# A change to a kernel

A Trainium2 kernel in raw Bass. Each change is traced through the code before it is run; then its result is given, and at the end why.

## The inputs

From the reference program:

~~~python
D_MODEL = 1024
BATCH = 1
SEQ = 256
DEPTH = 1
N_DIFF_HEADS = 4
DIFF_HEAD_DIM = 64
DIFF_V_DIM = 2 * DIFF_HEAD_DIM
DIFF_WIDTH = N_DIFF_HEADS * DIFF_V_DIM
N_MLSTM_HEADS = 4
MLSTM_QK_DIM = 64
MLSTM_V_DIM = 128
MLSTM_WIDTH = N_MLSTM_HEADS * MLSTM_V_DIM
MIX_WIDTH = DIFF_WIDTH + MLSTM_WIDTH
CONV_WIDTH = 4
CHUNK = 64
Q_BLOCK = 128
D_FF = 4 * D_MODEL
ROPE_THETA = 10000.0
EPS = 1e-6
IN_SIZES = (
    N_DIFF_HEADS * 2 * DIFF_HEAD_DIM,
    N_DIFF_HEADS * 2 * DIFF_HEAD_DIM,
    DIFF_WIDTH,
    N_MLSTM_HEADS * MLSTM_QK_DIM,
    N_MLSTM_HEADS * MLSTM_QK_DIM,
    MLSTM_WIDTH,
    MLSTM_WIDTH,
    N_MLSTM_HEADS,
    N_MLSTM_HEADS,
)
IN_WIDTH = sum(IN_SIZES)
IN_OFFSETS = tuple(int(o) for o in np.cumsum(IN_SIZES)[:-1])
CONV_CH = 2 * N_MLSTM_HEADS * MLSTM_QK_DIM
DEPTH_2 = 2
N_HEADS = 16
HEAD_DIM = D_MODEL // N_HEADS
ROPE_DIM = HEAD_DIM // 4
ROPE_THETA_2 = 500000.0
ATTN_SCALE = HEAD_DIM ** -0.5
N_DIL = len(DILATED_PAIRS)
BAND_BLOCK = 128
def setup_inputs(seed=0):
    out = dict(first_inputs(seed))
    for name, value in second_inputs(seed + 1).items():
        if name != "x":
            out[name + "_2"] = value
    return out
def setup_inputs(seed=0):
    import zlib
    import numpy as np
    out = dict(_drawn_inputs(seed))
    spreads = {}
    factors = {'conv_b': 5.146,
     'b_igate': 8.0,
     'lambda_q2': 5.863,
     'lambda_k2': 8.0,
     'a_q_norm_2': 5.524,
     'a_k_norm_2': 6.022,
     'b_q_norm_2': 7.272,
     'b_k_norm_2': 7.165,
     'ffn_conv_b_2': 8.0,
     'lambda_q1': 8.0,
     'lambda_k1': 8.0}
    for name, (base, spread) in spreads.items():
        noise = np.random.default_rng([zlib.crc32(name.encode()), seed]).standard_normal(out[name].shape)
        drawn = base * np.exp(spread * noise) if base else spread * noise
        out[name] = __import__('jax').numpy.asarray(drawn.astype(out[name].dtype))
    for name, factor in factors.items():
        out[name] = (out[name] * factor).astype(out[name].dtype)
    return out
~~~

## The kernel

This version passes the check below. Parts that the changes do not touch are left out, as marked.

~~~python
from contextlib import ExitStack, contextmanager
import numpy as np
import concourse.bass as bass
import concourse.mybir as mybir
F32 = mybir.dt.float32
F32R = mybir.dt.float32r
ALU = mybir.AluOpType
ACT = mybir.ActivationFunctionType
AX = mybir.AxisListType
P = 128
S = 256
TOK = S // P
D = 1024
KT = D // P
HD = 64
# ... lines 16 to 21 left out
VD = 128
# ... lines 23 to 27 left out
ROT = 16
# ... lines 29 to 32 left out
HP = P // 2
# ... lines 34 to 37 left out
def constant_tables():
# ... lines 39 to 42 left out
    src = np.arange(P)
# ... lines 44 to 55 left out
    for qt in range(TOK):
        mask_a[:, qt, 0:S] = allowed(0, token_at[qt * P:(qt + 1) * P][:, None], token_at[None, :])
        for half in range(2):
            own = token_at[qt * P + half * HP:qt * P + (half + 1) * HP]
# ... lines 60 to 63 left out
    row, col = np.arange(P)[:, None], np.arange(P)[None, :]
# ... lines 65 to 69 left out
        both = np.stack([np.cos(ang), np.sin(ang)])
# ... lines 71 to 73 left out
        both = rope(500000.0, ROT, tokens).transpose(0, 2, 1, 3)
# ... lines 75 to 90 left out
class Plan:
    def __init__(self, stages):
        self.stage, tally, self.nq = {}, {}, 0
        for s in stages:
            s.base = dict(tally)
            s.q0 = self.nq
            per = dict(s.counts)
# ... lines 98 to 115 left out
    def at(self, s, key, k, i=0):
        per = s.per.get(key, 0) if s.trips > 1 else 0
        v = s.base.get(key, 0) + k
        return v if per == 0 else i * per + v
    def filled(self, s, name, i=0):
        bank, n = s.use[name]
        return self.at(s, ("bank", bank), n + 1, i)
    def free(self, s, name, i=0):
        bank, n = s.use[name]
# ... lines 125 to 130 left out
LS_BANKS, LO_BANKS = (3, 6, 7, 3), (4, 6, 7, 5)
# ... lines 132 to 137 left out
def norm_stage(name, banks, scale=None, **more):
    uses = [(f"h{j}", banks[j]) for j in range(4)] + ([("scale", scale)] if scale is not None else [])
    return Stage(name, uses=uses, counts={"hiT": 8, "mh": 4, "ms": 2, "rstd": 2, "ln_norm": 2, **more})
def fine_stage(name, banks, scale, **more):
    uses = [(f"h{k}", banks[k % 4]) for k in range(8)] + [("scale", scale)]
# ... lines 143 to 145 left out
def row_out_quarters():
    return [None] * 3 + ["r2"] + [None] * 3 + ["r3"]
def row_out_uses():
    return [("r0", 0), ("r2", 2), ("r1", 1), ("r3", 3)]
def attention_uses(n):
    out = []
# ... lines 152 to 167 stand in the diff
        uses=[("dq0", 0), ("dq1", 1), ("gate_t", 7), ("dk0", 2), ("dk1", 3)]
        + [("mqk0", 4), ("mqk1", 5), ("mqk2", 6), ("mqk3", 7)]
        + [("dv0", 0), ("dv1", 1), ("qt0", 6), ("qt1", 7), ("kt0", 6), ("kt1", 7)],
        quarters=[None] * 3 + ["dq1"] + [None] * 3 + ["dk1"] + up_quarters("mqk") + [None] * 3 + ["dv1"],
        counts={"gates": 5, "lnf": 2, "gate_w": 2, "rot": 4, "cv": 4, "conv": 4, "ecv": 1, "mqk": 2, "dve_step": 13,
                "act_step": 2})
    uses = [("mv0", 2), ("mv1", 3), ("gate_m", 0), ("mo0", 0), ("mo1", 1)]
    for u in range(2 * NH1):
        uses += [(f"sA{u}", 6), (f"sB{u}", 7), (f"p{u}", 4), (f"o{u}", 5)]
# ... lines 177 to 235 left out
def blocks_kernel(nc, ins, out, at_const, at_col, at_row):
    plan = make_plan()
    st = plan.stage
    at, filled, free = plan.at, plan.filled, plan.free
    with ExitStack() as ctx:
        def sb(name, shape, dt=F32):
            return ctx.enter_context(nc.sbuf_tensor(name, shape, dt))
        def sem(name):
            return ctx.enter_context(nc.semaphore(name))
        ps = ctx.enter_context(nc.psum_tensor("ps", [P, 8, 512], F32))
# ... lines 246 to 253 left out
        u32 = sb("u32", [P, 4 * S])
        u_hi = sb("u_hi", [P, 4 * S], F32R)
        u_lo = sb("u_lo", [P, 4 * S], F32R)
        hid = sb("hid", [P, 4, S])
        qT = sb("qT", [P, 12, S])
        oT_hi = sb("oT_hi", [P, KT, S], F32R)
        oT_lo = sb("oT_lo", [P, KT, S], F32R)
        kT = sb("kT", [P, 12, S])
        vv = sb("vv", [P, TOK, 1536])
        sm = sb("sm", [P, 2, 512])
        prob = sb("prob", [P, 3, 512])
        pts = sb("pts", [P, 2, 512])
# ... lines 266 to 272 stand in the diff
        small = sb("small", [P, 256])
        gt_in = sb("gt_in", [P, KT * 8])
        atok = sb("atok", [P, 3, TOK, 4])
        tabs = sb("tabs", [P, 8, TOK, 2, ROT])
        gq = sb("gq", [P, 8])
# ... lines 278 to 281 left out
        def col(name, j=None, n=1):
            a, w = at_col[name]
            return cols[:, a:a + w] if j is None else cols[:, a + j:a + j + n]
# ... lines 285 to 287 left out
        ident = const("ident")
        gm = xn[0:4, :, :].rearrange("p t (r s) -> p (t r) s", s=S)
        scaled = o_sb[:, 0, :].rearrange("p (f s) -> p f s", s=S)
        rbc = o_sb[:, 1, TOK * P:TOK * P + S]
        second = xn[:, 1, :].rearrange("p (f s) -> p f s", s=S)
        summed = xn[:, 0, :].rearrange("p (f s) -> p f s", s=S)
        rope_r = o_sb[:, 1, 512:512 + 64 * TOK].rearrange("p (c t d) -> p c t d", c=2, t=TOK)
# ... lines 295 to 305 stand in the diff
        cell = {}
        def stat(name, n=1):
            if name not in cell:
                cell[name] = (sum(m for _, m in cell.values()), n)
            a, m = cell[name]
            return small[:, a:a + m]
        mqkT = kT[:, 4:8, :]
        turned_keys = prob
# ... lines 314 to 318 left out
        def v_own(qt, half):
            a = 512 + half * 512
            return vv[:, qt, a:a + 512]
# ... lines 322 to 325 left out
        def vm(tok):
            return vv[:, tok, 512:512 + 4 * 132].rearrange("p (h c) -> p h c", c=132)
        full = [sem(f"full{b}") for b in range(8)]
        drained = [sem(f"drained{b}") for b in range(8)]
        loaded = [sem(f"loaded{q}") for q in range(SLOTS)]
        hi_done = [sem(f"hi_done{q}") for q in range(SLOTS)]
        lo_done = [sem(f"lo_done{q}") for q in range(SLOTS)]
        used = [sem(f"used{q}") for q in range(SLOTS)]
        s = {n: sem(n) for n in (
            "x_in00", "x_in01", "x_in10", "x_in11", "ident_in", "gain_in", "cols_in", "const_in", "const_late", "rows_in",
# ... lines 336 to 342 stand in the diff
            return drained[stg.use[name][0]], filled(stg, name, i)
        def is_free(stg, name, i=0):
            return drained[stg.use[name][0]], free(stg, name, i)
        def bank(stg, name):
            return stg.use[name][0]
        def was_read(stg, n, i):
            by = stg.released[n]
            if isinstance(by, str):
                return is_full(stg, by, i)
# ... lines 352 to 354 left out
        def after_sum(name, rows_):
            return [[is_drained(st[name], f"{rows_}{2 * t + h}") for h in range(2)] for t in range(TOK)]
# ... lines 357 to 380 left out
        def _(sp):
# ... lines 382 to 477 left out
            for hf in range(2):
                attention_weights(st[f"half_b{hf}"], hf, ins["b_w_qkv"][0], 1)
# ... lines 480 to 482 left out
            for b, (t, h) in enumerate(((0, 0), (0, 1), (1, 0), (1, 1))):
                sp.wait_ge(*is_drained(st["ffn_b_tail"], f"acc{2 * t + h}"))
                sp.dma_start(out[0, t * P:(t + 1) * P, h * 512:(h + 1) * 512],
                             x[:, t, h * 512:(h + 1) * 512]).then_inc(s["stored"], 16)
            sp.wait_ge(s["stored"], 64)
        def units_a(hf):
            mask = const("mask_a", "p (t c) -> p t c", dict(t=TOK))
            for pr in range(4):
# ... lines 491 to 514 stand in the diff
        MIX_STEPS = len(VALUE_TILES) + len(GATE_TILES)
        MIX_SPLIT = (2, 3, 5, 7, 9, 10)
        GATE_STEP, HEAD_STEP, FIRST_TURN = 4, 7, 12
        @block.tensor
        def _(pe):
# ... lines 520 to 527 left out
            def dense_rows(stg, i, n0, names, turned=None, tiles=range(KT), after=None, of=(aT_hi, aT_lo), ready=None,
                           each=None, tokens=range(TOK)):
                for k in tiles:
# ... lines 531 to 538 left out
                    if each:
                        pe.wait_ge(*is_drained(st[turned], f"h{k}"))
                    elif turned and kk == 0:
                        pe.wait_ge(*is_drained(st[turned], f"h{q}"))
                    wh, wl = (w[:, slot, kk * 512:(kk + 1) * 512] for w in (w_hi, w_lo))
                    for t in tokens:
                        o = ps[:, bank(stg, names[t]), :]
                        if k == 0:
                            pe.wait_ge(*is_free(stg, names[t], i))
# ... lines 548 to 559 left out
            def dense_cols(stg, i, n0, names, turned=None, after=None, order=BY_PAIRS, each=None, fold=False):
                for q, (pair, deep) in enumerate(order):
                    slot = await_weights(stg, n0 + q, i)
                    for kk in range(4):
# ... lines 564 to 568 left out
                        for f in (2 * pair, 2 * pair + 1):
                            c0 = kk * 2 * P + (f % 2) * P
# ... lines 571 to 670 left out
            def spread_scale(name):
                stg = st[name]
                pe.wait_ge(s["rstd"], at(stg, "rstd", 2))
                pe.wait_ge(*is_free(stg, "scale"))
# ... lines 675 to 678 left out
                last.then_inc(full[b], 1)
            def pick_scale(name):
                stg = st[name]
                pe.wait_ge(s["rstd"], at(stg, "rstd", 2))
                pe.wait_ge(*is_free(stg, "scale"))
# ... lines 684 to 689 left out
                last.then_inc(full[b], 1)
            def scores(stg, un, u):
                banks = [bank(stg, f"s{h}{u}") for h in "AB"]
                for h in "AB":
                    pe.wait_ge(*is_free(stg, f"s{h}{u}"))
                for c, W, g, qt in un["scores"]:
                    for half in range(2):
                        q0 = half * HP
                        for h in range(2):
                            r = slice(h * HD, (h + 1) * HD)
                            last = pe.matmul(ps[q0:q0 + HP, banks[h], c:c + W],
                                             qT[r, g, qt * P + q0:qt * P + q0 + HP],
                                             kT[r, g, 0:W], start=True, stop=True)
                            if half and not un["own"] and c:
                                last.then_inc(full[banks[h]], 1)
                for j, g in enumerate(un["own"]):
                    for half in range(2):
                        q0 = un["queries"][0] * P + half * HP
                        own = slice(q0, q0 + HP)
                        for h in range(2):
                            r = slice(h * HD, (h + 1) * HD)
                            last = pe.matmul(ps[half * HP:(half + 1) * HP, banks[h], S + j * HP:S + (j + 1) * HP],
# ... lines 712 to 777 stand in the diff
                    b = bank(stg, names[h])
                    pe.wait_ge(*is_free(stg, names[h], i))
                    for j in range(2):
                        for t in range(TOK):
                            last = pe.transpose(ps[:, b, j * S + t * P:j * S + (t + 1) * P],
                                                src[:, t, (2 * h + j) * P:(2 * h + j + 1) * P], ident)
                    last.then_inc(full[b], 1)
# ... lines 785 to 787 left out
            pe.wait_ge(s["zeroed"], 1)
            spin(6, ps[:, 3, 0:P], hid[:, 0, 0:P])
            pe.wait_ge(s["ident_in"], 16)
# ... lines 791 to 800 left out
            pe.wait_ge(s["gate_w"], at(S_, "gate_w", 2))
            pe.wait_ge(*is_free(S_, "gate_t"))
# ... lines 803 to 808 left out
            last.then_inc(full[7], 1)
# ... lines 810 to 819 left out
            for u in range(MIX_STEPS):
# ... lines 821 to 823 left out
                if u < n:
                    pr, qt, W = units[u]["head"], units[u]["tok"], units[u]["W"]
                    for c in "AB":
                        pe.wait_ge(*is_free(S_, f"s{c}{u}"))
                    for half in range(2):
                        q0 = half * HP
# ... lines 830 to 855 left out
                    for t in range(units[v]["tiles"]):
# ... lines 857 to 1057 left out
        def _(act):
# ... lines 1059 to 1074 left out
            def turned(stg, gain, ks=range(KT)):
# ... lines 1076 to 1082 left out
            def turned_fine(stg, gain, ks):
                for k in ks:
                    act.wait_ge(*is_full(stg, f"h{k}"))
                    o = ps[:, bank(stg, f"h{k}"), (k // 4) * S:(k // 4 + 1) * S]
                    act.activation(aT_hi[:, k, :], o, ACT.Copy, scale=gain[:, k:k + 1]).then_inc(s["hiT"], 1)
# ... lines 1088 to 1098 left out
            def keep_scale(stg):
                act.wait_ge(*is_full(stg, "scale"))
                b = bank(stg, "scale")
                act.activation(rbc[:], ps[:, b, 0:S], ACT.Copy).then_inc(drained[b], 1)
            def post_square(out_stage, rows_, t, h):
                n = 2 * t + h
                act.wait_ge(*is_full(out_stage, f"{rows_}{n}"))
# ... lines 1106 to 1113 left out
            def first_split(slot):
                act.wait_ge(loaded[slot], 16)
                act.activation(w_hi[:, slot, :], w_in[:, slot, :], ACT.Copy).then_inc(hi_done[slot], 1)
            def exps(stg, un, u):
                for h in range(2):
                    act.wait_ge(*is_drained(stg, f"s{'AB'[h]}{u}"))
                    for i, (c, W, _) in enumerate(un["rows"]):
                        sc = score_ring[u % 3][:, h, c:c + W]
                        last = act.activation(sc, sc, ACT.Exp, scale=-1.0,
                                              bias=stat(f"nmax{u % 2}", 4)[:, 2 * i + h:2 * i + h + 1],
                                              accum_out=stat(f"den{u % 2}", 4)[:, 2 * i + h:2 * i + h + 1])
# ... lines 1125 to 1151 stand in the diff
                src = ps[:, b, :] if src is None else src
                act.activation(dst, src, ACT.Copy, scale=scale).then_inc(drained[b], 1)
            def evac_q(stg, name, i, j0, scale):
                act.wait_ge(*is_full(stg, name, i))
                b = bank(stg, name)
                v = ps[:, b, :].rearrange("p (j s) -> p j s", j=2)
                last = act.activation(qT[:, j0:j0 + 2, :], v, ACT.Copy, scale=scale)
                last.then_inc(drained[b], 1)
            def evac_k(stg, name, i, j0, scale):
                act.wait_ge(*is_full(stg, name, i))
                b = bank(stg, name)
                act.activation(kT[:, j0:j0 + 2, :], ps[:, b, :].rearrange("p (j s) -> p j s", j=2), ACT.Copy,
                               scale=scale).then_inc(drained[b], 1)
            act.dma_start(consts[:, 0:P], ins["consts"][:, 0:P]).then_inc(s["ident_in"], 16)
            act.dma_start(col("g_mix"), ins["cols"][:, 0:KT]).then_inc(s["gain_in"], 16)
            act.dma_start(cols[:, KT:], ins["cols"][:, KT:]).then_inc(s["cols_in"], 16)
# ... lines 1168 to 1172 left out
            act.activation(w_hi[:, 0, 0:512], w_in[:, 0, 0:512], ACT.Copy).then_inc(s["first_hi"], 1)
            act.wait_ge(loaded[0], 16)
            act.activation(w_hi[:, 0, 512:QW], w_in[:, 0, 512:QW], ACT.Copy).then_inc(hi_done[0], 1)
# ... lines 1176 to 1245 left out
            for u in range(MIX_STEPS):
# ... lines 1247 to 1260 left out
                if 2 <= u < n + 2:
# ... lines 1262 to 1265 left out
                    W = units[v]["tiles"] * P
                    act.activation(pts[:, v % 2, 0:W], ps[:, 4, 0:W], ACT.Copy).then_inc(drained[4], 1)
                if u < n:
# ... lines 1269 to 1271 left out
                    W = units[u]["W"]
# ... lines 1273 to 1378 left out
            def project_heads(S_, i, groups, layer, units):
# ... lines 1380 to 1403 left out
                for g in range(groups):
                    q0 = g * 12
# ... lines 1406 to 1431 left out
            def ffn(tag, layer):
                W = 2 * S
                cw = col(f"cw2{tag}").rearrange("p (j c) -> p j c", c=16)
                def halves(stg, i, names, fs):
# ... lines 1436 to 1555 left out
            for hf in range(2):
                S_ = st[f"half_b{hf}"]
                chain.enter(S_, 0)
                units = list(units_b(hf))
# ... lines 1560 to 1564 left out
        @block.gpsimd
        def _(pool):
            pool.memset(hid[:, 0, :], 0.0).then_inc(s["zeroed"], 1)
            pool.memset(gt_hi.bitcast(F32), 0.0)
            pool.memset(gt_lo.bitcast(F32), 0.0).then_inc(s["zeroed"], 1)
# ... lines 1570 to 1599 stand in the diff
                    pool.wait_ge(*is_drained(stg, names[f], i))
                    pool.wait_ge(s["conv"], at(stg, "conv", 4 * (n - 2) + f + 1, i))
                    pool.tensor_tensor(scaled[:, f, :], summed[:, f, :], rbc[:], ALU.mult).then_inc(s["scaled"], 1)
            def scale_ffn(tag):
                S_ = st[f"ffn_{tag}_head"]
                pool.wait_ge(*is_drained(st[f"norm_ffn_{tag}"], "scale"))
                scale_up(S_, 0, A4, 1)
                scale_up(S_, 0, B4, 2)
                S_ = st[f"ffn_{tag}_loop"]
# ... lines 1609 to 1619 stand in the diff
            chain = Chain(dve, "dve_step")
            link = chain.link
            def split(stg, n, i=0):
                if stg.q0 + n + SLOTS >= plan.nq:
                    return
                slot = plan.slot(stg, n)
                dve.wait_ge(hi_done[slot], plan.turn(stg, n, i, SLOTS) + 1)
                dve.tensor_tensor(w_lo[:, slot, :], w_in[:, slot, :], w_hi[:, slot, :].bitcast(F32),
                                  ALU.subtract).then_inc(lo_done[slot], 1)
# ... lines 1629 to 1631 left out
            def turned(stg, gain, ks=range(KT)):
                for k in ks:
# ... lines 1634 to 1640 left out
                    if k % 2 == 1:
                        ins_.then_inc(drained[b], 1)
            LOW, HIGH = range(KT // 2), range(KT // 2, KT)
            def turned_fine(stg, gain, ks):
                for k in ks:
                    dve.wait_ge(s["hiT"], at(stg, "hiT", k + 1))
                    b = bank(stg, f"h{k}")
                    dve.scalar_tensor_tensor(out=aT_lo[:, k, :], in0=ps[:, b, (k // 4) * S:(k // 4 + 1) * S],
                                             scalar=gain[:, k:k + 1], in1=aT_hi[:, k, :].bitcast(F32), op0=ALU.mult,
                                             op1=ALU.subtract).then_inc(drained[b], 1)
            def norm_mean(stg, t, squares):
                dve.wait_ge(s["mh"], at(stg, "mh", squares))
                m = stat("mh", 4)
                dve.tensor_tensor(stat("ms", 2)[:, t:t + 1], m[:, 2 * t:2 * t + 1], m[:, 2 * t + 1:2 * t + 2],
                                  ALU.add).then_inc(s["ms"], 1)
            def token_scale(stg, src):
                dve.tensor_copy(stat("rtok", 2), src)
                dve.tensor_scalar(stat("rtok8", 2), src, HD ** -0.5, None, ALU.mult).then_inc(s["rtok"], 1)
                dve.wait_ge(s["rtok"], at(stg, "rtok", 1))
            def post_keep(out_stage, rows_, gain, t, h):
                b = 2 * t + h
                sl = slice(h * 512, (h + 1) * 512)
                dve.wait_ge(s["msq"], at(st["post_mix" if out_stage is st["out1"] else "post_mlp"], "msq", b + 1))
                dve.tensor_tensor(xn[:, t, sl], ps[:, b, :], gain[:, sl], ALU.mult).then_inc(drained[b], 1)
            def post_mean(stg, t):
                m = stat("msq", 4)
                dve.wait_ge(s["msq"], at(stg, "msq", 2 * t + 2))
                dve.tensor_tensor(stat("pms", 2)[:, t:t + 1], m[:, 2 * t:2 * t + 1], m[:, 2 * t + 1:2 * t + 2],
                                  ALU.add).then_inc(s["pms"], 1)
            def post_add(stg, out_stage, rows_, t, hs=range(2)):
                dve.wait_ge(s["prstd"], at(stg, "prstd", t + 1))
                for h in hs:
                    sl = slice(h * 512, (h + 1) * 512)
                    dve.wait_ge(*is_drained(out_stage, f"{rows_}{2 * t + h}"))
                    dve.scalar_tensor_tensor(out=x[:, t, sl], in0=xn[:, t, sl], scalar=stat("prstd", 2)[:, t:t + 1],
                                             in1=x[:, t, sl], op0=ALU.mult, op1=ALU.add).then_inc(s["x_new"], 1)
            def sum_half(out_stage, rows_, t, h):
                b = 2 * t + h
                sl = slice(h * 512, (h + 1) * 512)
                dve.wait_ge(*is_full(out_stage, f"{rows_}{b}"))
                dve.tensor_tensor(x[:, t, sl], ps[:, b, :], x[:, t, sl], ALU.add).then_inc(drained[b], 1)
            def first_split(slot):
                dve.wait_ge(hi_done[slot], 1)
                dve.tensor_tensor(w_lo[:, slot, :], w_in[:, slot, :], w_hi[:, slot, :].bitcast(F32),
                                  ALU.subtract).then_inc(lo_done[slot], 1)
            def maxima(stg, un, u):
                if u >= 3:
                    dve.wait_ge(*is_full(stg, f"pB{u - 3}"))
                for h in range(2):
                    b = bank(stg, f"s{'AB'[h]}{u}")
                    dve.wait_ge(*is_full(stg, f"s{'AB'[h]}{u}"))
                    for i, (c, W, mask) in enumerate(un["rows"]):
                        dve.sem_inc(s["unit"], 1)
                        last = dve.tensor_tensor_reduce(
# ... lines 1695 to 1729 stand in the diff
                j = un["tok"] * 8 + un["head"]
                if v >= 2:
                    dve.wait_ge(s["oms"], at(st["mix"], "oms", v - 1))
                dve.tensor_tensor_reduce(out=rt[:, v % 2, :], in0=o, in1=o, scale=1.0 / VD, scalar=0.0, op0=ALU.mult,
                                         op1=ALU.add, accum_out=stat("oms", 16)[:, j:j + 1]).then_inc(s["oms"], 1)
# ... lines 1735 to 1738 left out
            turned(nrm, col("g_mix"), range(2))
            dve.wait_ge(s["first_hi"], 1)
            dve.tensor_tensor(w_lo[:, 0, 0:512], w_in[:, 0, 0:512], w_hi[:, 0, 0:512].bitcast(F32),
                              ALU.subtract).then_inc(s["first_lo"], 1)
            dve.wait_ge(hi_done[0], 1)
            dve.tensor_tensor(w_lo[:, 0, 512:QW], w_in[:, 0, 512:QW], w_hi[:, 0, 512:QW].bitcast(F32),
                              ALU.subtract).then_inc(lo_done[0], 1)
# ... lines 1746 to 1754 left out
            dve.wait_ge(s["gate_w"], 1)
            dve.tensor_tensor(gt_parts[1], gt_read, gt_parts[0].bitcast(F32), ALU.subtract).then_inc(s["gate_w"], 1)
# ... lines 1757 to 1760 left out
            dve.tensor_scalar(stat("nrstd", 2), stat("rstd", 2), -1.0, None, ALU.mult).then_inc(s["rtok"], 1)
            dve.wait_ge(s["rows_in"], 16)
            lam = row("lambda").rearrange("p (v d) -> p v d", v=4)
# ... lines 1764 to 1854 left out
            def head_scale(g):
                dve.wait_ge(*is_full(S_, f"lo{g}"))
                den = ps[:, LO_BANKS[g], :].rearrange("p (t c) -> p t c", t=2)[:, :, VD:VD + 1]
# ... lines 1858 to 1887 left out
            for u in range(MIX_STEPS):
                if 1 <= u <= n:
                    v = u - 1
                    W = units[v]["W"]
# ... lines 1892 to 1899 left out
                if u < n:
                    W = units[u]["W"]
# ... lines 1902 to 1905 left out
                        dve.sem_inc(s["unit"], 1)
# ... lines 1907 to 2018 left out
            def project_heads(S_, i, groups, layer, units):
# ... lines 2020 to 2028 left out
                def rotated_heads(names, j):
                    dve.wait_ge(s["rs8"], at(S_, "rs8", n[0] // 2, i))
                    for t in range(TOK):
# ... lines 2032 to 2040 left out
                        r1, r2 = (rt[:, c, :].rearrange("p (h d) -> p h d", d=ROT) for c in range(2))
# ... lines 2042 to 2046 left out
                for g in range(groups):
                    q0 = g * 12
# ... lines 2049 to 2072 left out
            def ffn(tag):
                W = 2 * S
# ... lines 2075 to 2229 left out
def lay_out(inputs):
# ... lines 2231 to 2234 left out
    unit = {n: np.asarray(v) for n, v in inputs.items()}
# ... lines 2236 to 2265 left out
    return packed, at_col, np.ascontiguousarray(np.concatenate(list(rows.values()))[None], dtype=np.float32), at_row
# ... lines 2267 to 2286 left out
~~~

## The check

Each version is built for the chip and then run in the instruction-level simulator with its race detector on. The run must end, and the outputs must be finite and agree with the reference within bounds. A version can fail by a data race, a semaphore race, a deadlock, NaN or inf, wrong values, a read of memory that it has not written, or a refusal by the build. The simulator fills memory that was never written with NaN and refuses most reads of bytes that still belong to an earlier tile. The race detector takes semaphore waits and drains, with what follows from them, as order. Queue order serves between TensorE's matmuls and transposes, except in the row-tile case below; on another engine it does not order a compute instruction's write after an earlier compute instruction's read, whatever the distance. It also counts as data races, when nothing orders them, two engines on one PSUM bank and 32-partition quadrant, reads included; two matmuls from different row tiles of one tiling mode into one bank and quadrant; and two Pool instructions in which different Q7 cores both read or both write the same 16 partitions, the cores being counted from each operand's start partition. A wait on an engine's compute instruction covers its earlier compute instructions. Most reads of SBUF or PSUM bytes last written under another tensor's name are refused, padding included.

## Change 1, to the kernel above

~~~diff
--- before.py
+++ after.py
@@ -152,16 +152,16 @@
     for u in range(n):
         out += [(f"sA{u}", 2 * (u % 2)), (f"sB{u}", 2 * (u % 2) + 1), (f"pA{u}", 4), (f"pB{u}", 5)]
         if u % 2:
-            out.append((f"o{u // 2}", 6 + u // 2 % 2))
+            out += [(f"oX{u // 2}", 6), (f"oY{u // 2}", 7)]
     return out
 def joined_uses(half):
     out = []
     for u in range(4):
         a, b = ((0, 1), (2, 3))[u % 2] if half == 0 else ((0, 2), (1, 3))[u % 2]
-        out += [(f"sA{u}", a), (f"sB{u}", b), (f"pA{u}", 4), (f"pB{u}", 5), (f"o{u}", 6 + u % 2)]
+        out += [(f"sA{u}", a), (f"sB{u}", b), (f"pA{u}", 4), (f"pB{u}", 5), (f"oX{u}", 6), (f"oY{u}", 7)]
     return out
-JOINED_COUNTS = {"prob": 8, "rd": 4, "rdb": 4, "bc": 4, "ohi": 4, "olo": 4}
-ATTENTION_COUNTS = {"prob": 16, "rd": 8, "rdb": 8, "bc": 4, "ohi": 4, "olo": 4}
+JOINED_COUNTS = {"prob": 8, "rd": 4, "diag": 4, "ohi": 8}
+ATTENTION_COUNTS = {"prob": 16, "rd": 8, "diag": 8, "ohi": 8}
 def make_plan():
     in1 = Stage(
         "in1",
@@ -266,7 +266,8 @@
         xq = sb("xq", [P, TOK, 512])
         sqb = sb("sqb", [P, TOK, 512])
         rt = sb("rt", [P, 2, P])
-        rden_wide = sb("rden_wide", [P, 3, S])
+        diag = sb("diag", [P, 3, S])
+        ident_pair = sb("ident_pair", [P, HP])
         consts = sb("consts", [P, sum(n for _, n in at_const.values())])
         cols = sb("cols", [P, sum(n for _, n in at_col.values())])
         rows = sb("rows", [P, sum(n for _, n in at_row.values())])
@@ -295,11 +296,11 @@
         pdf = qT[:, 8:11, :]
         gi = qT[0:4, 11, :]
         score_ring = (sm[:], xq[:], sqb[:])
-        turned_ring = (prob[:, 0:2, :], pts[:])
+        turned_at = (prob[:].rearrange("p a c -> p (a c)")[:, 0:768], prob[:].rearrange("p a c -> p (a c)")[:, 768:1536],
+                     pts[:].rearrange("p a c -> p (a c)")[:, 0:768], hid[:].rearrange("p a c -> p (a c)")[:, 0:768])
+        turned_ring = [b_.rearrange("p (r c) -> p r c", r=2) for b_ in turned_at]
         pdf = qT[:, 8:11, :]
         gi = qT[0:4, 11, :]
-        sums_over = [hid[:, j, :] for j in range(2)]
-        headed = [hid[:, 2 + j, :] for j in range(2)]
         gt_hi, gt_lo = (o_[:, 0:2, :].rearrange("p a s -> p (a s)") for o_ in (oT_hi, oT_lo))
         gt_parts = [g_.rearrange("p (k g c) -> p k g c", g=2, c=32)[:, :, :, 0:4] for g_ in (gt_hi, gt_lo)]
         gt_read = gt_in[:].rearrange("p (k g c) -> p k g c", g=2, c=4)
@@ -336,7 +337,7 @@
             "rows_late", "gate_in", "first_in", "first_hi", "first_lo", "stored", "ln_norm", "ln_post", "hiT", "mh", "ms", "rstd", "rtok", "conv", "act_step", "dve_step",
             "gates", "lnf", "rot", "cv", "ecv", "mqk", "prob", "pd", "oms", "wm",
             "orstd", "osq", "hms", "dm", "ovar", "sig", "sq", "ms8", "rs8", "silu", "u", "uhi", "ulo", "msq", "pms", "prstd", "x_new",
-            "half", "scaled", "r2", "lam", "zeroed", "const_ready", "gate_w", "unit", "rd", "rdb", "bc", "ohi", "olo")}
+            "half", "scaled", "r2", "lam", "zeroed", "const_ready", "gate_w", "unit", "rd", "diag", "pair", "ohi")}
         def is_full(stg, name, i=0):
             return full[stg.use[name][0]], filled(stg, name, i)
         def is_drained(stg, name, i=0):
@@ -491,24 +492,32 @@
                 for qt in range(TOK):
                     yield dict(k=hf * 4 + pr, residues=True, per=2, at=pr * P, own=(pr, 4 + pr),
                                scores=[(0, S, 8 + pr, qt)], rows=[(0, S + P, mask[:, qt, :])], queries=[qt],
-                               values=[(0, pr * P, 0, P), (1, pr * P, 0, P)], turned=[0, P])
+                               scaled=(0, 0, 0))
         def units_b(hf):
             mask = const("causal")
             for pr in range(4):
                 yield dict(k=hf * 4 + pr, residues=False, per=1, own=(),
                            scores=[(0, P, pr, 0), (P, S, pr, 1)],
                            rows=[(0, P, mask[:, P:2 * P]), (P, S, mask)], queries=[0, 1],
-                           values=[(0, pr * P, 0, S), (1, pr * P, P, P)], turned=[0, S])
+                           at=pr * P, scaled=(0, 1, 1))
         def units_diff():
             for pr in range(NH1):
                 for qt in range(TOK):
                     yield dict(tok=qt, head=pr, W=(qt + 1) * P, tiles=qt + 1,
                                values=[(t, vv[:, t, pr * P:(pr + 1) * P]) for t in range(qt + 1)])
-        def heads_to(a, un):
+        def heads_to(a, un, z):
             v = a[:, un["k"], :]
-            return v.rearrange("p (c s r) -> p r s c", s=4, r=4) if un["residues"] else v
-        def heads_from(a, un):
-            return a.rearrange("p (r s c) -> p r s c", s=4, c=16) if un["residues"] else a
+            if un["residues"]:
+                return v.rearrange("p (c s r) -> p r s c", s=4, r=4)[:, 2 * z:2 * z + 2, :, :]
+            return v.rearrange("p (t h c) -> p h t c", t=TOK, h=2)[:, z, :, :]
+        def heads_from(b, un):
+            v = ps[:, b, 0:P]
+            return v.rearrange("p (r s c) -> p r s c", s=4, c=16) if un["residues"] else \
+                v.rearrange("p (t c) -> p t c", t=TOK)
+        def values_at(u, units):
+            per = units[0]["per"]
+            j = u // per - 2
+            return j if u % per == 0 and 0 <= j < len(units) // per else None
         VALUE_TILES = ((0, 1), (2,), (3,), (4, 5), (6,), (7,))
         GATE_TILES = tuple(((k, (0, 1)),) for k in range(4)) + \
             tuple(((k, (t,)), (k + 1, (t,))) for t in range(TOK) for k in (4, 6))
@@ -712,66 +721,82 @@
                                              qT[r, g, own], kT[r, g, own], start=True, stop=True)
                             if (j, half) == (1, 1):
                                 last.then_inc(full[banks[h]], 1)
-            def turn_unit(stg, v):
+            def turn_unit(stg, un, v):
+                banks = [bank(stg, f"p{r}{v}") for r in "AB"]
+                for r in "AB":
+                    pe.wait_ge(*is_free(stg, f"p{r}{v}"))
+                pe.wait_ge(s["diag"], at(stg, "diag", v + 1))
                 for h in range(2):
-                    b = bank(stg, f"p{'AB'[h]}{v}")
-                    pe.wait_ge(*is_free(stg, f"p{'AB'[h]}{v}"))
-                    pe.wait_ge(s["prob"], at(stg, "prob", 2 * v + h + 1))
                     for t in range(3):
-                        last = pe.transpose(ps[:, b, t * P:(t + 1) * P],
-                                            score_ring[v % 3][:, h, t * P:(t + 1) * P], ident)
-                    last.then_inc(full[b], 1)
-            def turn_sums(stg, un, v, b):
-                pe.wait_ge(s["rdb"], at(stg, "rdb", v + 1))
-                for j, qt in enumerate(un["queries"]):
-                    pe.transpose(ps[:, b, S + qt * P:S + (qt + 1) * P], rden_wide[:, v % 3, j * P:(j + 1) * P], ident)
-                for h in "AB":
-                    pe.wait_ge(*is_drained(stg, f"p{h}{v}"))
-            def own_values(un, v, b):
-                turned, qt = turned_ring[v % 2], un["queries"][0]
-                for half in range(2):
-                    q = half * HP
-                    for h in range(2):
-                        c = un["at"] + h * HD
-                        last = pe.matmul(ps[h * HD:(h + 1) * HD, b, qt * P + q:qt * P + q + HP],
-                                         v_own(qt, half)[:, c:c + HD], turned[:, h, S + q:S + q + HP],
-                                         start=False, stop=(half == 1))
-                return last
-            def unit_values(un, v, b):
-                turned = turned_ring[v % 2]
-                q0, n = un["queries"][0] * P, len(un["values"])
-                for m, (t, c, at_, W) in enumerate(un["values"]):
-                    for h in range(2):
-                        last = pe.matmul(ps[h * HD:(h + 1) * HD, b, q0 + at_:q0 + at_ + W],
-                                         vv[:, t, c + h * HD:c + (h + 1) * HD],
-                                         turned[:, h, un["turned"][m]:un["turned"][m] + W],
-                                         start=(m == 0), stop=(m == n - 1 and not un["own"]))
-                return own_values(un, v, b) if un["own"] else last
+                        d0 = (2 * un["scaled"][t] + h) * HP
+                        for r in range(2):
+                            rows_ = slice(r * HP, (r + 1) * HP)
+                            for c in range(2):
+                                c0 = t * P + c * HP
+                                last = pe.matmul(ps[c * HP:(c + 1) * HP, banks[r], (3 * h + t) * HP:(3 * h + t + 1) * HP],
+                                                 score_ring[v % 3][rows_, h, c0:c0 + HP],
+                                                 diag[rows_, v % 3, d0:d0 + HP], start=True, stop=True)
+                            if (h, t) == (1, 2):
+                                last.then_inc(full[banks[r]], 1)
+            def value_items(units, j, z, r, h):
+                un = units[units[0]["per"] * j]
+                rows_ = slice(r * HP, (r + 1) * HP)
+                c = slice(un["at"] + h * HD, un["at"] + (h + 1) * HD)
+                t0 = 3 * h * HP
+                if un["per"] == 1:
+                    turned = turned_ring[j % 4]
+                    return [(vv[rows_, 0, c], turned[rows_, z, t0:t0 + P], slice(0, P)),
+                            (vv[rows_, 1, c], turned[rows_, z, t0 + P:t0 + P + HP], slice(HP, P))]
+                v = 2 * j + z
+                turned, qt = turned_ring[v % 4], units[v]["queries"][0]
+                return [(vv[rows_, t, c], turned[rows_, :, t0 + t * HP:t0 + (t + 1) * HP], slice(0, P)) for t in range(TOK)] + \
+                    [(v_own(qt, q)[rows_, c], turned[rows_, q, t0 + P:t0 + P + HP], slice(q * HP, (q + 1) * HP))
+                     for q in range(2)]
+            def values(stg, units, j, part):
+                banks = [bank(stg, f"o{z}{j}") for z in "XY"]
+                if part == 0:
+                    for z in "XY":
+                        pe.wait_ge(*is_free(stg, f"o{z}{j}"))
+                    for r in "AB":
+                        pe.wait_ge(*is_drained(stg, f"p{r}{units[0]['per'] * (j + 1) - 1}"))
+                items = {(r, h): value_items(units, j, r ^ part, r, h) for r in range(2) for h in range(2)}
+                n = len(items[0, 0])
+                for m in range(n):
+                    for r in range(2):
+                        for h in range(2):
+                            w, src, cols_ = items[r, h][m]
+                            last = pe.matmul(ps[h * HD:(h + 1) * HD, banks[r ^ part], cols_], w, src,
+                                             start=(part == 0 and m == 0), stop=(part == 1 and m == n - 1))
+                        if part == 1 and m == n - 1:
+                            last.then_inc(full[banks[r ^ part]], 1)
+            def between(stg, v):
+                banks = [bank(stg, f"p{r}{v}") for r in "AB"]
+                for r in range(2):
+                    rows_ = slice(r * HP, (r + 1) * HP)
+                    for c in range(2):
+                        pe.matmul(ps[c * HP:(c + 1) * HP, banks[r], 0:HP], ident_pair[rows_, :], ident_pair[rows_, :],
+                                  start=True, stop=True)
             def attention(stg, units, v_names, behind):
-                n = len(units)
-                for u in range(1, n + 2):
+                n, per = len(units), units[0]["per"]
+                for u in range(1, n + per + 1):
                     if u + 1 < n:
                         scores(stg, units[u + 1], u + 1)
-                    if u <= n:
-                        turn_unit(stg, u - 1)
-                    if u >= 2:
-                        v = u - 2
-                        un = units[v]
-                        j, i = divmod(v, un["per"])
-                        b = bank(stg, f"o{j}")
-                        if i == 0:
-                            pe.wait_ge(*is_free(stg, f"o{j}"))
-                        turn_sums(stg, un, v, b)
-                        if v == 0:
+                    j = values_at(u, units)
+                    if j is not None:
+                        if j == 0:
                             for nm in v_names:
                                 pe.wait_ge(*is_drained(stg, nm))
-                        last = unit_values(un, v, b)
-                        if i == un["per"] - 1:
-                            last.then_inc(full[b], 1)
+                        values(stg, units, j, 0)
+                    if u <= n:
+                        turn_unit(stg, units[u - 1], u - 1)
+                    elif j is not None:
+                        between(stg, n - 1)
+                    if j is not None:
+                        values(stg, units, j, 1)
                     if u in behind:
                         behind[u]()
             def heads_ready(halves):
-                return [(s["olo"], at(halves[k // 4], "olo", k % 4 + 1)) for k in range(KT)]
+                return [is_drained(halves[k // 4], f"oY{k % 4}") for k in range(KT)]
             def turn_heads(stg, names, i, n_rot, src=xq):
                 pe.wait_ge(s["rot"], at(stg, "rot", n_rot, i))
                 for h in range(2):
@@ -1125,27 +1150,23 @@
                     last.then_inc(s["prob"], 1)
             def attention(stg, units, last):
                 n, per = len(units), units[0]["per"]
-                for u in range(1, n + 4):
+                for u in range(1, n + per + 1):
                     if u <= n:
                         v = u - 1
                         b = bank(stg, f"pA{v}")
                         act.wait_ge(*is_full(stg, f"pA{v}"))
-                        act.activation(turned_ring[v % 2][:, 0, 0:3 * P], ps[:, b, 0:3 * P], ACT.Copy)\
-                            .then_inc(drained[b], 1)
+                        act.activation(turned_ring[v % 4][:, 0, :], ps[:, b, 0:3 * P], ACT.Copy).then_inc(drained[b], 1)
                     if u == n - 1:
                         split(stg, last)
+                    j = values_at(u, units)
+                    if j is not None:
+                        for z in range(2):
+                            un, name = units[per * j], f"o{'XY'[z]}{j}"
+                            act.wait_ge(*is_full(stg, name))
+                            act.activation(heads_to(oT_hi, un, z), heads_from(bank(stg, name), un), ACT.Copy)\
+                                .then_inc(s["ohi"], 1)
                     if u + 1 < n:
                         exps(stg, units[u + 1], u + 1)
-                    j, i = divmod(u - 1 - per, per)
-                    if i == 0 and 0 <= j < n // per:
-                        act.wait_ge(*is_full(stg, f"o{j}"))
-                        act.activation(sums_over[j % 2], ps[:, bank(stg, f"o{j}"), S:2 * S], ACT.Copy)\
-                            .then_inc(s["bc"], 1)
-                    j, i = divmod(u - 2 - per, per)
-                    if i == 0 and 0 <= j < n // per:
-                        act.wait_ge(*is_drained(stg, f"o{j}"))
-                        act.activation(heads_to(oT_hi, units[per * j]), heads_from(headed[j % 2], units[per * j]),
-                                       ACT.Copy).then_inc(s["ohi"], 1)
             def evac_v(stg, name, i, dst, scale, src=None):
                 act.wait_ge(*is_full(stg, name, i))
                 b = bank(stg, name)
@@ -1570,30 +1591,14 @@
             for t in range(TOK):
                 last = pool.memset(vm(t)[:, :, VD:VD + 1], 1.0)
             last.then_inc(s["const_ready"], 1)
+            pool.wait_ge(s["ident_in"], 16)
+            pool.tensor_tensor(ident_pair[:], ident[:, 0:HP], ident[:, HP:P], ALU.add).then_inc(s["pair"], 1)
             S_ = st["in1"]
             pool.wait_ge(s["ecv"], at(S_, "ecv", 1))
             for j in range(2):
                 pool.tensor_tensor(mqkT[:, 2 * j:2 * j + 2, :].rearrange("p a b -> p (a b)"),
                                    hid[:, 2 * j:2 * j + 2, :].rearrange("p a b -> p (a b)"),
                                    u32[:, j * 512:(j + 1) * 512], ALU.mult).then_inc(s["mqk"], 1)
-            def low_part(stg, units, j):
-                un = units[units[0]["per"] * j]
-                pool.wait_ge(s["ohi"], at(stg, "ohi", j + 1))
-                pool.tensor_tensor(heads_to(oT_lo, un), heads_from(headed[j % 2], un),
-                                   heads_to(oT_hi, un).bitcast(F32), ALU.subtract).then_inc(s["olo"], 1)
-            def wide_parts(stg, units):
-                n, per = len(units), units[0]["per"]
-                for v in range(n):
-                    m = 2 * len(units[v]["queries"])
-                    pool.wait_ge(s["rd"], at(stg, "rd", v + 1))
-                    pool.tensor_copy(rden_wide[:, v % 3, 0:m * HD].rearrange("p (h d) -> p h d", d=HD),
-                                     stat(f"rden{v % 3}", 4)[:, 0:m].unsqueeze(2).broadcast_to([P, m, HD]))\
-                        .then_inc(s["rdb"], 1)
-                    j, i = divmod(v - 2 - per, per)
-                    if i == 0 and j >= 0:
-                        low_part(stg, units, j)
-                for j in range((n - 3) // per, n // per - 1):
-                    low_part(stg, units, j)
             A4, B4 = [f"a{f}" for f in range(4)], [f"b{f}" for f in range(4)]
             def scale_up(stg, i, names, n):
                 for f in range(4):
@@ -1609,11 +1614,7 @@
                 with trips(pool, S_) as i:
                     scale_up(S_, i, A4, 1)
                     scale_up(S_, i, B4, 2)
-            for hf in range(2):
-                wide_parts(st[f"half_a{hf}"], list(units_a(hf)))
             scale_ffn("a")
-            for hf in range(2):
-                wide_parts(st[f"half_b{hf}"], list(units_b(hf)))
             scale_ffn("b")
         @block.vector
         def _(dve):
@@ -1695,35 +1696,39 @@
                             out=score_ring[u % 3][:, h, c:c + W], in0=ps[:, b, c:c + W], in1=mask, scale=1.0, scalar=BIG,
                             op0=ALU.add, op1=ALU.min, accum_out=stat(f"nmax{u % 2}", 4)[:, 2 * i + h:2 * i + h + 1])
                     last.then_inc(drained[b], 1)
+            def scales(stg, un, v):
+                m = 2 * len(un["queries"])
+                rden = stat(f"rden{v % 3}", 4)[:, 0:m]
+                dve.wait_ge(s["prob"], at(stg, "prob", 2 * v + 2))
+                dve.reciprocal(rden, stat(f"den{v % 2}", 4)[:, 0:m]).then_inc(s["rd"], 1)
+                dve.wait_ge(s["rd"], at(stg, "rd", v + 1))
+                dve.tensor_tensor(diag[:, v % 3, 0:m * HP].rearrange("p (m c) -> p m c", c=HP),
+                                  ident_pair[:].unsqueeze(1).broadcast_to([P, m, HP]),
+                                  rden.unsqueeze(2).broadcast_to([P, m, HP]), ALU.mult).then_inc(s["diag"], 1)
             def attention(stg, units, last):
                 n, per = len(units), units[0]["per"]
-                for u in range(1, n + 3):
+                dve.wait_ge(s["pair"], 1)
+                scales(stg, units[0], 0)
+                for u in range(1, n + per + 1):
+                    if u + 1 < n:
+                        maxima(stg, units[u + 1], u + 1)
                     if u <= n:
                         v = u - 1
-                        m = 2 * len(units[v]["queries"])
                         b = bank(stg, f"pB{v}")
-                        dve.wait_ge(s["prob"], at(stg, "prob", 2 * v + 2))
-                        dve.reciprocal(stat(f"rden{v % 3}", 4)[:, 0:m], stat(f"den{v % 2}", 4)[:, 0:m])\
-                            .then_inc(s["rd"], 1)
-                        if u + 1 < n:
-                            maxima(stg, units[u + 1], u + 1)
                         dve.wait_ge(*is_full(stg, f"pB{v}"))
-                        dve.tensor_copy(turned_ring[v % 2][:, 1, 0:3 * P], ps[:, b, 0:3 * P]).then_inc(drained[b], 1)
+                        dve.tensor_copy(turned_ring[v % 4][:, 1, :], ps[:, b, 0:3 * P]).then_inc(drained[b], 1)
+                    if u < n:
+                        scales(stg, units[u], u)
                     if u == n - 1:
                         split(stg, last)
-                    j, i = divmod(u - 1 - per, per)
-                    if i == 0 and 0 <= j < n // per:
-                        b = bank(stg, f"o{j}")
-                        dve.wait_ge(s["bc"], at(stg, "bc", j + 1))
-                        if j >= 2:
-                            dve.wait_ge(s["olo"], at(stg, "olo", j - 1))
-                        dve.tensor_tensor(headed[j % 2], ps[:, b, 0:S], sums_over[j % 2], ALU.mult)\
-                            .then_inc(drained[b], 1)
-                un = units[n - per]
-                dve.wait_ge(s["ohi"], at(stg, "ohi", n // per))
-                dve.wait_ge(s["olo"], at(stg, "olo", n // per - 1))
-                dve.tensor_tensor(heads_to(oT_lo, un), heads_from(headed[(n // per - 1) % 2], un),
-                                  heads_to(oT_hi, un).bitcast(F32), ALU.subtract).then_inc(s["olo"], 1)
+                    j = values_at(u, units)
+                    if j is not None:
+                        for z in range(2):
+                            un, name = units[per * j], f"o{'XY'[z]}{j}"
+                            b = bank(stg, name)
+                            dve.wait_ge(s["ohi"], at(stg, "ohi", 2 * j + z + 1))
+                            dve.tensor_tensor(heads_to(oT_lo, un, z), heads_from(b, un),
+                                              heads_to(oT_hi, un, z).bitcast(F32), ALU.subtract).then_inc(drained[b], 1)
             def sum_square(un, v):
                 dve.wait_ge(*is_drained(st["mix"], f"o{v}"))
                 o = o_sb[:, un["tok"], un["head"] * P:(un["head"] + 1) * P]
~~~

### Trace

1. The hunks, in order.
- `attention_uses`, `joined_uses`: `o{j}` becomes `oX{j}` in bank 6 and `oY{j}` in bank 7. Counts drop `rdb`, `bc`, `olo`, add `diag`; `ohi` becomes 8.
- `rden_wide` is replaced by `diag` [P,3,256] and `ident_pair` [P,64].
- `turned_ring` becomes four 768-column views (two in `prob`, one in `pts`, one in `hid`); `sums_over` and `headed` go.
- Semaphores `diag` and `pair` replace `rdb`, `bc`, `olo`.
- Units gain `scaled`; `heads_to` takes a half `z` and `heads_from` a bank; `values_at` is new.
- PE: `turn_unit` uses 64×64 matmuls; `values` and `between` are new; `heads_ready` waits on `oY` drained.
- ACT: copies `pA` to the ring and `oX`/`oY` to `oT_hi`.
- Pool: builds `ident_pair`; `wide_parts` and `low_part` go.
- DVE: `scales`; `oT_lo` is formed from PSUM.

2. Counts. `units_a` yields 8 units, `per=2`, four pairs, two `ohi` each: 8. `units_b` yields 4 units, `per=1`: `ohi` 8, `diag` 4. Both tables agree. `values_at` gives j=0..3 at u=4,6,8,10 for A and u=2..5 for B; the loops end at u=10 and u=5. SBUF grows by 256 bytes a partition.

3. `ident_pair[p,c]` is `ident[p,c] + ident[p,64+c]`, so 1 where c = p mod 64. Pool waits `ident_in` 16, DVE waits `pair` 1, and PE reaches `between` after `diag` waits that follow. All operands are SBUF from partition 0. The preceding Pool memsets write `hid`, `gt_hi`, `gt_lo` and `vm`, none of them `ident_pair`, all from partition 0.

4. `turn_unit`. The output is bank r, partitions c·64, columns (3h+t)·64: keys `t*P + c*HP..` by queries of half r, scaled by `diag` column block `2*scaled[t]+h`. This matches `rden` index `2*i+h`. For B, t=0 is row 0 and t=1,2 are row 1, as `(0,1,1)` says. Do two row tiles share a bank? r=0 writes only bank 4 and r=1 only bank 5, and `is_free` precedes both. The `diag` wait at v+1 follows DVE's `prob` wait at 2v+2, which covers both exps.

5. Values, arithmetic. B: item one contracts key half r of tile 0 against columns `t0:t0+P` (query tiles 0 and 1, half z) into columns 0:128. Item two takes t=2 into columns 64:128. The two parts supply both key halves. The output (t,c) matches `heads_to` `[:, z]` of "(t h c)". A: bank z is unit 2j+z, columns are (query half, 64), t=2 is the own block; `heads_to` takes residues 2z, 2z+1, shape [P,2,4,16] on both sides. `start=True` falls only on part 0, m=0, once per bank and h, on disjoint quadrants covering columns 0:128. The Trainium skill, PSUM, states that a start clears the bank only on the quadrants written, so h=1 leaves h=0 intact.

6. Ring reuse. ACT writes slot v%4 after `pA{v}` is full. A, v=4, slot 0: `turn_unit(4)` runs at u=5, and `values(0)` finished both parts at u=4, earlier in the TensorE queue, so the full signal covers those reads. v=6, slot 2: written at u=7, read by j=1 at u=6. v=7: u=8, slot 3, read at u=6. At u=4, between the parts of j=0 (slots 0, 1), `turn_unit(3)` fills slot 3, a different slot. Each reuse is covered.

7. `score_ring`, `diag`, `rden`. `maxima(u+1)` keeps its wait on `pB{u-2}` full, which is the last increment of that turn. `scales(u)` overwrites `diag[u%3]`, last read by `turn_unit(u-3)`; DVE waited on `pB{u-1}` full just before. `rden{v%3}` was last read by the `diag` instruction of v-3, whose count PE waited on before that full signal. `den{v%2}`: `exps(u+1)` at ACT step u overwrites what `reciprocal(u-1)` read; ACT first waits `pA{u-1}` full, which follows `diag` ≥ u. `nmax` slot (u+1)%2: `exps(u-1)` read it, and `scales(u-1)` waited on `prob` 2u before `maxima(u+1)`.

8. Deadlock. PE step u: `scores(u+1)` needs the banks of `maxima(u-1)`, done at DVE step u-2. `values(j,0)` needs `oX{j-1}`, `oY{j-1}` drained, issued by DVE at an earlier step, and `p{per(j+1)-1}` drained: for B at u=2 that is `p0`, step 1; for A at u=4 it is `p1`, step 2. `turn_unit(u-1)` needs `scales(u-1)` at DVE step u-1, needing `exps(u-1)` at ACT step u-2. ACT step u waits on `o{j}` full from PE step u. Every wait points backward.

9. PSUM readers. ACT reads the o bank after full; DVE reads it after `ohi` 2j+z+1 and raises drained. `oY` drained is DVE's later instruction, so `heads_ready` covers `oX` and both `oT_hi` writes.

10. Row tiles in `values`. Part 0: r=0 (rows 0:64) writes bank 6, r=1 (rows 64:128) bank 7. Part 1: `banks[r ^ part]` sends r=0 to bank 7 and r=1 to bank 6, on partitions `h*HD:(h+1)*HD`, the same quadrants. All have K=64 and M=64, one tiling mode. So bank 6 is written by row tile 0 and then by row tile 64. What orders them? No increment is attached to any part 0 matmul: `then_inc` needs `part == 1 and m == n - 1`.

11. Between the parts stands `turn_unit(u-1)`, with waits on `p{u-2}` drained and `diag` ≥ u. Does either follow from part 0? B, u=2: `p0` drained comes from ACT and DVE step 1, and `diag` 2 from `scales(1)` at DVE step 1, after `prob` 4 from the prologue exps. All follow from PE work no later than `turn_unit(0)`, before `values(0,0)`. A, u=4: `p2` drained and `scales(3)` come from step 3, again before part 0. The turn's own matmuls are 64×64 too, so the tiling mode does not change.

12. The last trip (u=10 for A, u=5 for B) has no turn. `between` issues four 64×64 matmuls with no wait at all. Banks 4 and 5 are safe there: part 0 waited on `p{n-1}` drained, and each bank keeps its row tile. But spacing in the queue is not order: the check states queue order does not serve across row tiles of one tiling mode in one bank and quadrant. The Trainium skill, PSUM, says different row tiles may not access one bank at once and that software must synchronise them, with a collision error or wrong sums otherwise. In-order completion does not show that part 1 starts after part 0 ends.

13. The next pair's part 0 swaps the tiles back, but waits on `is_free` of both o banks, which follows the full signals.

14. Remaining places. `between` writes bank 4/5 after their last drain; whether the next stage's writer is ordered after it rests on lines left out. `turned_at` views keep the names `prob`, `pts`, `hid`, and all 384 columns per row are written before reading; other users of `hid`, ffn among them, are in lines left out. `split` moved no index. The builder's handling of the three-dimensional moving operand and the fp32 64×64 matmuls is not printed; `scores` already uses K=64, M=64.

15. Weighing. Arithmetic, counts and waits close. The certain fault in the printed lines is step 10 to 12: two row tiles of one tiling mode write banks 6 and 7 on the same quadrants with no semaphore edge. It is present on every schedule and is first met at j=0, u=4, of the first attention stage. The forecast is a data race of the PSUM bank kind; a build refusal or the leftover `between` writes rank below it.

Verdict before the run: it fails with a data race (chance of passing: 20 in 100).

### Result

The version failed with a data race.

~~~text
PsumBankConflict: PSUM bank conflict (core 0): PE WRITE(ps) and the earlier PE WRITE(ps) both use PSUM bank 7, partitions 0-31, and nothing orders them: the earlier instruction is PE instruction #2474 and engine PE is only synchronized with PE instructions through #2447. PSUM collision: two Tensor Engine matmuls from different row tiles (stationary operands at SBUF partitions 64 and 0, tiling mode 64x64) write the same PSUM bank quadrant (partitions 0-63 and 0-63) without ordering. The PE array runs different row tiles of one tiling mode concurrently; on trn2 this is NRT error 1004 (PSUM_COLLISION) at 4 or more fp32 columns per matmul and silently wrong sums at 1-2 columns.
Prior Instruction I-3021 :  PE Matmult out=[dt.float32@ps_set+3648:[[4096, 64], [1, 64]]] in=[dt.float32@prob_set+99584:[[1536, 64], [1, 64]], dt.float32@vv_set+199168:[[3072, 64], [1, 64]]] start_tensor_calc=False stop_tensor_calc=False tile_size=(64, 64) tile_position=(64, 0) 
Current Instruction I-3050 :  PE Matmult out=[dt.float32@ps_set+3584:[[4096, 64], [1, 128]]] in=[dt.float32@prob_set+768:[[1536, 64], [384, 2], [1, 64]], dt.float32@vv_set:[[3072, 64], [1, 64]]] start_tensor_calc=False stop_tensor_calc=False tile_size=(64, 64) tile_position=(0, 0) 
~~~

## Trying a fix

Steps 10 to 12 found this. I-3021 is part 0 of j=0, row tile 64, bank 7, columns 64 to 127 (3648 = 7*512+64); I-3050 is part 1, row tile 0, bank 7 from 3584. PE is synchronized only through #2447. The repair here is to count part 0's completion and wait for it before part 1.

~~~diff
--- before.py
+++ after.py
@@ -161,6 +161,6 @@
         out += [(f"sA{u}", a), (f"sB{u}", b), (f"pA{u}", 4), (f"pB{u}", 5), (f"oX{u}", 6), (f"oY{u}", 7)]
     return out
-JOINED_COUNTS = {"prob": 8, "rd": 4, "diag": 4, "ohi": 8}
-ATTENTION_COUNTS = {"prob": 16, "rd": 8, "diag": 8, "ohi": 8}
+JOINED_COUNTS = {"prob": 8, "rd": 4, "diag": 4, "vpart": 4, "ohi": 8}
+ATTENTION_COUNTS = {"prob": 16, "rd": 8, "diag": 8, "vpart": 4, "ohi": 8}
 def make_plan():
     in1 = Stage(
@@ -338,5 +338,6 @@
             "gates", "lnf", "rot", "cv", "ecv", "mqk", "prob", "pd", "oms", "wm",
             "orstd", "osq", "hms", "dm", "ovar", "sig", "sq", "ms8", "rs8", "silu", "u", "uhi", "ulo", "msq", "pms", "prstd", "x_new",
-            "half", "scaled", "r2", "lam", "zeroed", "const_ready", "gate_w", "unit", "rd", "diag", "pair", "ohi")}
+            "half", "scaled", "r2", "lam", "zeroed", "const_ready", "gate_w", "unit", "rd", "diag", "pair", "vpart",
+            "ohi")}
         def is_full(stg, name, i=0):
             return full[stg.use[name][0]], filled(stg, name, i)
@@ -760,4 +761,6 @@
                     for r in "AB":
                         pe.wait_ge(*is_drained(stg, f"p{r}{units[0]['per'] * (j + 1) - 1}"))
+                if part == 1:
+                    pe.wait_ge(s["vpart"], at(stg, "vpart", j + 1))
                 items = {(r, h): value_items(units, j, r ^ part, r, h) for r in range(2) for h in range(2)}
                 n = len(items[0, 0])
@@ -770,4 +773,6 @@
                         if part == 1 and m == n - 1:
                             last.then_inc(full[banks[r ^ part]], 1)
+                if part == 0:
+                    last.then_inc(s["vpart"], 1)
             def between(stg, v):
                 banks = [bank(stg, f"p{r}{v}") for r in "AB"]
~~~

The last matmul of part 0 raises `vpart`, and a wait on it covers the earlier ones, so both banks are ordered before the row tiles swap. Each stage has four pairs, hence four increments in both tables. The wait looks only at earlier PE work, so it cannot deadlock. One semaphore is added, which restores the count before the change. The remaining risk is a fault hidden behind the first, such as another user of `hid` or `prob` in left-out lines. Chance of passing: 77 in 100.

The patched version passed the check.

The run confirms that waiting for part 0 removes the reported conflict and that no second fault showed; the patched version was not run on a chip. The patch cures the fault. It gives up only the freedom of part 1 to start before part 0 has completed. `between` stays, but the order now comes from the wait and not from it. The printed lines show no other place to mend.

## Why change 1 failed

Rule, from the message and the Trainium skill, PSUM, which agree: matmuls from different row tiles of one tiling mode need software order on a shared bank quadrant. Before the change, `unit_values` and `own_values` took all 128 partitions of `vv` and of the turned weights, so each output bank was written by one full-height row tile and queue order was enough. Within a stage the older `scores` is still safe, because each row tile keeps its own `banks[h]` there. An increment on the last part 0 matmul fires on its completion, and the Trainium skill, TensorE, says that matmuls complete in program order, so the wait covers all of part 0.

The trace in hindsight. Steps 10 and 11 decided it: the swap by `r ^ part`, and the finding that the turn's waits follow only from earlier PE work. Step 10 followed bank 6; the message names bank 7, since part 1 issues r=0 first.

The build accepted the three-dimensional moving operand doubted in step 14. The patched version keeps `between` and the `hid` ring slot, and it passed, so neither doubt of step 14 about them showed as a fault in the check. The "prologue exps" of step 11 and the `hid` users of step 14 rested on left-out lines.

To carry over. When different row tiles of one tiling mode take turns on a PSUM bank quadrant, in one accumulation or in several, find before the second tile's matmul a wait that follows from an increment on the first tile's last matmul or a later one, or an explicit drain between the two. Matmuls placed between them, and waits met by earlier work, do not give that order.
